# A change to a kernel

A Trainium2 kernel in raw Bass. Each change is traced through the code before it is run; then its result is given, and at the end why.

## The inputs

From the reference program:

~~~python
D_MODEL = 1024
BATCH = 1
SEQ = 256
DEPTH = 2
HEAD_DIM = 64
RWKV_DIM = 3 * D_MODEL // 8
CONV_DIM = D_MODEL // 4
ATTN_DIM = D_MODEL - RWKV_DIM - CONV_DIM
RWKV_HEADS = RWKV_DIM // HEAD_DIM
CONV_GROUPS = CONV_DIM // HEAD_DIM
ATTN_HEADS = ATTN_DIM // HEAD_DIM
DECAY_LORA = 32
ICLR_LORA = 32
VRES_LORA = 16
GATE_LORA = 64
RWKV_IN = 3 * RWKV_DIM + DECAY_LORA + ICLR_LORA + GATE_LORA
CONV_IN = 3 * CONV_DIM
ATTN_IN = 3 * ATTN_DIM
N_IN = RWKV_IN + CONV_IN + ATTN_IN
CONV_WIDTH = 3
DILATED_PATTERNS = ((128, 1), (512, 4), (2048, 16))
ATTN_BLOCK = 128
DIL_SPAN = ATTN_BLOCK * 16
ROPE_THETA = 10000.0
D_FF = 3584
N_EXPERTS = 8
TOP_K = 2
MOE_BLOCK = 128
N_DENSE = (DEPTH + 1) // 2
N_MOE = DEPTH // 2
NORM_EPS = 1e-6
GN_EPS = 64e-5
kernel_name = 'hybrid_rwkv7_shortconv_dilatedattn_moe'
~~~

The reference program's inputs, by name, type and shape:

~~~text
x: float32 [1, 256, 1024]
mix_norm: float32 [2, 1024]
w_in: float32 [2, 1024, 3200]
tshift_mu: float32 [2, 1280]
vres_w_in: float32 [1, 1024, 16]
vres_mu: float32 [1, 16]
vres_v0: float32 [1, 384]
vres_v2: float32 [1, 16, 384]
decay_w0: float32 [2, 384]
decay_w2: float32 [2, 32, 384]
iclr_a0: float32 [2, 384]
iclr_a2: float32 [2, 32, 384]
gate_g2: float32 [2, 64, 384]
k_k: float32 [2, 384]
k_a: float32 [2, 384]
r_k: float32 [2, 6, 64]
ln_x_w: float32 [2, 384]
ln_x_b: float32 [2, 384]
conv_w: float32 [2, 3, 256]
conv_out_norm: float32 [2, 4, 64]
q_norm: float32 [2, 64]
k_norm: float32 [2, 64]
attn_out_norm: float32 [2, 6, 64]
w_o: float32 [2, 1024, 1024]
ffn_norm: float32 [2, 1024]
dense_wg: float32 [1, 1024, 3584]
dense_wu: float32 [1, 1024, 3584]
dense_wd: float32 [1, 3584, 1024]
router: float32 [1, 1024, 8]
moe_wg: float32 [1, 8, 1024, 3584]
moe_wu: float32 [1, 8, 1024, 3584]
moe_wd: float32 [1, 8, 3584, 1024]
~~~

## The kernel

This version passes the check below. Parts that the changes do not touch are left out, as marked.

~~~python
from contextlib import ExitStack
import numpy as np
import concourse.bass as bass
from concourse import mybir
F32 = mybir.dt.float32
F32R = mybir.dt.float32r
I32 = mybir.dt.int32
U32 = mybir.dt.uint32
U8 = mybir.dt.uint8
ALU = mybir.AluOpType
ACT = mybir.ActivationFunctionType
AX = mybir.AxisListType
P = 128
D = 1024
T = 256
L = 2
KT = D // P
RW = 384
NRT = RW // P
HEADS = 6
HD = 64
N_IN = 3200
F = 3584
NE = 8
C = 64
NC = T // C
CW = 512
# ... lines 28 to 44 left out
PARAM_COLS = {}
# ... lines 46 to 49 left out
    PARAM_COLS[_name] = (_at, _n)
    _at += _n
N_PARAM = _at
def constant_tables():
    c = np.zeros((P, N_CONST), np.float32)
    def put(name, a):
        at, n = CONST_COLS[name]
# ... lines 57 to 82 left out
    put("iota", np.tile(i, (P, 1)))
# ... lines 84 to 93 left out
    masks = np.zeros((P, 2, 6, C), np.float32)
    for lev in range(6):
        b = 1 << lev
        near = in_chunk // (2 * b) == col // (2 * b)
        masks[:, 0, lev] = near & (in_chunk // b % 2 == 1) & (col // b % 2 == 0)
# ... lines 99 to 105 stand in the diff
        ring = ctx.enter_context(nc.sbuf_tensor("ring", [P, SLOTS, HALF], F32))
        ARENA = 26100
        arena = ctx.enter_context(nc.sbuf_tensor("arena", [P, ARENA], F32))
        mask8 = ctx.enter_context(nc.sbuf_tensor("mask8", [P, 12 * C], U8))
        EXTRA = 3072
        spare = ctx.enter_context(nc.sbuf_tensor("spare", [P, EXTRA], F32))
# ... lines 112 to 121 left out
        psum = ctx.enter_context(nc.psum_tensor("bank", [P, 8, 512], F32))
        bank = [psum[:, b, :] for b in range(8)]
# ... lines 124 to 129 left out
            def take(self, n):
                a = self.at
                self.at += n
                assert self.at <= self.size, (self.at, self.size)
                return self.ap[:, a:a + n]
        keep = Region(arena[:, :], ARENA)
        cst = keep.take(N_CONST)
        prm = keep.take(L * N_PARAM)
# ... lines 138 to 140 left out
        router_w = keep.take(KT * NE).rearrange("p (k n) -> p k n", k=KT)
        xT = keep.take(KT * T).rearrange("p (k t) -> p k t", k=KT)
        hT = keep.take(KT * T).rearrange("p (k t) -> p k t", k=KT)
        small = keep.take(320)
        rms, eps, gn_eps = small[:, 300:302], small[:, 302:303], small[:, 303:304]
        conv_rms = small[:, 304:312]
        top_gap = small[:, 160:162]
# ... lines 148 to 183 left out
        conv_tmp = over.take(T)
        tok_b = tok_all[:, 0:2 * RW]
# ... lines 186 to 193 stand in the diff
        token_gate = moe.take(4 * NE).rearrange("p (b e n) -> p b e n", b=2, e=NE)
        slot_gates = moe.take(NE).rearrange("p (e a) -> p e a", e=NE)
# ... lines 196 to 201 stand in the diff
        assert dense.at <= 22 * T + 2 * RW
        mask_in = sq_qk.rearrange("p k t -> p (k t)")[:, 0:12 * C]
# ... lines 204 to 207 left out
        def const(name, rows=P):
            at, n = CONST_COLS[name]
            return cst[0:rows, at:at + n]
# ... lines 211 to 213 left out
        def spread(ap, n):
            return ap.rearrange("p (a m) -> p a m", a=1).to_broadcast([ap.shape[0], n, ap.shape[1]])
        def stretch(ap, n):
            return ap.rearrange("p (m a) -> p m a", a=1).to_broadcast([ap.shape[0], ap.shape[1], n])
# ... lines 218 to 236 left out
        ident = const("ident")
        ones = const("ones")
# ... lines 239 to 255 left out
        rt_ready = sem("rt_ready")
# ... lines 257 to 266 left out
        h_ready = sem("h_ready")
# ... lines 268 to 321 left out
        y_out = sem("y_out")
# ... lines 323 to 335 left out
        wo_added = sem("wo_added")
# ... lines 337 to 343 left out
        logit_done = sem("logit_done")
        pe_turned = sem("pe_turned")
        act_turned = sem("act_turned")
        route_sel = sem("route_sel")
        rank_done = sem("rank_done")
        route_act = sem("route_act")
        route_exp = sem("route_exp")
        flag_ready = sem("flag_ready")
        oh_ready = sem("oh_ready")
        rows_out = sem("rows_out")
# ... lines 354 to 359 stand in the diff
        from_set = sem("from_set")
        to_set = sem("to_set")
        out_set = sem("out_set")
# ... lines 363 to 374 left out
        dve_step = sem("dve_step")
# ... lines 376 to 414 left out
        slot_of, count_of, before = [], [], []
# ... lines 416 to 426 left out
        EXPERT = [(kind, j, hf) for kind, j in ORDER for hf in range(2)]
# ... lines 428 to 437 left out
        def half_rows(slot):
            return ring[:, slot, :].rearrange("p (i c) -> p i c", i=2)
# ... lines 440 to 445 stand in the diff
        block = ctx.enter_context(nc.Block())
        @block.sync
        def _(sp):
            sp.dma_start(x_tok, x.rearrange("(b p) d -> p b d", p=P)).then_inc(x_in, 16)
            sp.dma_start(cst[:, 0:2 * P], consts[:, 0:2 * P]).then_inc(ident_in, 16)
            sp.dma_start(cst[:, 2 * P:N_CONST], consts[:, 2 * P:N_CONST]).then_inc(consts_in, 16)
            sp.dma_start(prm, params).then_inc(consts_in, 16)
# ... lines 453 to 459 left out
            def mixers_done(l):
                sp.wait_ge(y_out, l + 1)
                sp.wait_ge(att_out, NRT * (l + 1))
            for n, (kind, l, j, hf, _) in enumerate(stream):
# ... lines 464 to 469 left out
                fetch(kind, slot, w, j, hf).then_inc(ring_in[slot], 16)
            def load_expert(e, i):
                kind, j, hf = EXPERT[i]
                w = {"g": moe_wg, "u": moe_wu, "d": moe_wd}[kind]
                fetch(kind, e_slot[i], w[e], j, hf).then_inc(ring_in[e_slot[i]], 16)
            AHEAD = EXPERT.index(("d", 0, 0)) + 1
            def moe_pass(p):
# ... lines 477 to 493 left out
                for i in range(AHEAD, PER_E):
                    sp.wait_ge(lo_ready, 2 * (base + (NE - 1) * PER_E + i - SLOTS + 1))
# ... lines 496 to 502 left out
        def _(pool):
            pool_steps = [0]
            def then(ins):
                pool_steps[0] += 1
                ins.then_inc(pool_step, 1)
                pool.wait_ge(pool_step, pool_steps[0])
# ... lines 509 to 524 left out
            for l in range(L):
                pool.wait_ge(unit_done, UNIT0[l] + N_UNITS[l])
                pool.tensor_copy(by_six(inv), spread(eye, 2 * HEADS)).then_inc(inv_init, 1)
                pool.tensor_copy(by_six(invT), spread(eye, 2 * HEADS)).then_inc(inv_init, 1)
# ... lines 529 to 535 left out
            def moe_pass(p):
# ... lines 537 to 542 left out
                def add_rows(e, at1):
                    pool.wait_ge(to_set, at1 + 1)
                    pool.wait_ge(yg_kept, at1 * 2 + 2)
                    pool.indirect_dma_start(out, bass.IndirectOffsetOnAxis(to_row[:, :], 0), yg, None,
                                            compute_op=ALU.add).then_inc(rows_out, 16)
# ... lines 548 to 556 left out
            pool.wait_ge(h_out, 16)
            pool.wait_ge(out_set, 16)
# ... lines 559 to 564 left out
        def _(pe):
            def mm(out_, lhsT, rhs, start=True, stop=True):
                return pe.matmul(out_, lhsT, rhs, start=start, stop=stop)
# ... lines 568 to 589 left out
            def spread_rms(n):
                pe.wait_ge(ms_ready, n + 1)
                for b in range(2):
                    last = mm(bank[SUM_BANKS[n]][:, T + b * P:T + (b + 1) * P], rms[:, b:b + 1].to_broadcast([P, P]), ident)
                last.then_inc(rn_ready, 1)
            def norm(n):
                for k in range(KT):
                    sum_squares(n, k)
                spread_rms(n)
# ... lines 599 to 609 left out
            def project(l, place, kind, n, first, final, u):
# ... lines 611 to 622 left out
                for k in range(KT):
                    w = half_cols(slot_of[ns[k // 4]])[:, k % 4, :]
                    if u == 0:
                        pe.wait_ge(h_ready, KT * 2 * l + k + 1)
# ... lines 627 to 642 left out
            def lora_product(kind, l, banks):
                for i in range(NRT):
                    o = bank[banks[i // 2]][:, i % 2 * T:i % 2 * T + T]
                    cols = slice(i * P, (i + 1) * P)
# ... lines 647 to 667 left out
            def recurrence(l):
# ... lines 669 to 779 left out
                def state_terms(c, lhs, rhs, start, stop):
                    for h in range(HEADS):
                        e = h % 2 * HD
                        last = pe.matmul(bank[4][e:e + HD, h // 2 * HD:(h // 2 + 1) * HD], token_block(lhs, h, c),
                                         token_block(rhs, h, c), start=start and h < 2, stop=stop,
                                         skip_group_check=True)
                    return last
                def outputs(chunks, lhs, rhs, first):
                    for h in range(HEADS):
                        for c in chunks:
                            q = c % 2 * C
                            last = pe.matmul(bank[(5, 2)[c // 2]][q:q + C, h * HD:(h + 1) * HD], block_of(lhs, h, c),
                                             token_block(rhs, h, c), start=first and h == 0, stop=not first,
                                             skip_group_check=True)
# ... lines 794 to 877 left out
            def turn_probs(l, h):
# ... lines 879 to 882 left out
                for b in range(3):
                    last = pe.transpose(bank[3][:, b * P:(b + 1) * P], probs[a % 2][:, b * P:(b + 1) * P], ident)
                last.then_inc(tp_done, 1)
            def times_v(l, h):
                a = HEADS * l + h
                pe.wait_ge(tp_kept, a + 1)
                cols = slice(h * HD, (h + 1) * HD)
# ... lines 890 to 895 stand in the diff
                for i in range(NRT):
                    for b in range(2):
                        at = i % 2 * T + b * P
                        last = pe.transpose(bank[(4, 3)[i // 2]][:, at:at + P],
                                            o_tok[:, b, 2 * i:2 * i + 2, :].rearrange("p h d -> p (h d)"), ident)
                last.then_inc(ot_done, 1)
            for l in range(L):
# ... lines 903 to 944 left out
                pe.wait_ge(y_out, l + 1)
                for j in range(4):
                    for m in (2 * j, 2 * j + 1):
                        last = out_products(l, (m,), RWKV)
                    last.then_inc(wo_done, 1)
# ... lines 950 to 959 stand in the diff
                        for q in range(4):
                            pe.wait_ge(lo_ready, DENSE0 + 4 * place_of[(kind, j)] + q + 1)
# ... lines 962 to 983 left out
                    def three_w(*a):
                        return three(*a, skip_group_check=True)
                    for kind, j in ORDER:
                        if kind == "d":
                            down(j)
# ... lines 989 to 1009 stand in the diff
            mm(bank[1][:, 8:16], const("tri"), sel[:, 8:16], True, False)
            mm(bank[1][:, 8:16], ones, sel[:, 0:8], False, True)
            mm(bank[1][:, 16:24], ones, sel[:, 0:8], True, False)
            mm(bank[1][:, 16:24], ones, sel[:, 8:16], False, True).then_inc(rank_done, 1)
            def moe_pass(p):
                def slot_pairs():
                    pe.wait_ge(pairs_ready, p + 1)
                    for e in range(NE):
                        for b in range(2):
                            last_ = mm(bank[7][:, 2 * e:2 * e + 2], onehot[:, b, e, :], token_gate[:, b, e, :],
                                       b == 0, b == 1)
                    last_.then_inc(pairs_done, 1)
                def turn_slots(at1):
                    pe.wait_ge(slots_in, at1 * 16 - 16 * p)
                    for f in range(2):
                        for i in range(4):
                            k = 4 * f + i
                            last_ = pe.transpose(bank[1 + 2 * f][:, i * P:(i + 1) * P], x_slots[:, k * P:(k + 1) * P],
                                                 ident)
# ... lines 1029 to 1039 stand in the diff
                        pe.wait_ge(ac_ready, at1 * NJ + (j - 1))
                    b = bank[(0 if kind == "g" else 2) + j % 2]
# ... lines 1042 to 1066 left out
                def expert(e, at1, last_one):
# ... lines 1068 to 1078 left out
                        column_chunk("g", 0, at1 + 1)
                    if not last_one:
# ... lines 1081 to 1089 stand in the diff
                slot_pairs()
                column_chunk("u", 0, first)
                with pe.Fori(0, NE - 1) as e:
                    expert(e, e + first, False)
                expert(NE - 1, first + NE - 1, True)
# ... lines 1095 to 1100 left out
        def _(act):
            steps = [0]
            def then(ins):
                steps[0] += 1
                ins.then_inc(act_step, 1)
                act.wait_ge(act_step, steps[0])
            def copy(o, i, **kw):
                return act.activation(o, i, ACT.Copy, **kw)
# ... lines 1109 to 1112 left out
            act.dma_start(router_w, router.rearrange("(k p) n -> p k n", p=P)).then_inc(inputs_in, 16)
            for i in range(4):
                act.wait_ge(x_turned, i + 1)
                copy(xT[:, 2 * i:2 * i + 2, :].rearrange("p k t -> p (k t)"), bank[i][:, :]).then_inc(x_kept, 1)
            def high_h(n):
                for k in range(KT):
                    act.wait_ge(h_ready, KT * n + k + 1)
                    copy(h_hi[:, k, :], hT[:, k, :]).then_inc(h_high, 1)
            def split_in(l, ch):
                for q in range(4):
                    n = halves[("in", l, ch, q // 2)]
# ... lines 1124 to 1130 stand in the diff
                    ks = slice(tiles * i, tiles * (i + 1))
# ... lines 1132 to 1137 stand in the diff
            def root(n):
                act.wait_ge(hs_rec, n + 1)
# ... lines 1140 to 1153 left out
            def keep_lora(l, n, o, banks, func, bias):
                act.wait_ge(lora_done, LORA0[l] + n + 1)
                for i in range(NRT):
                    src = bank[banks[i // 2]][:, i % 2 * T:i % 2 * T + T]
# ... lines 1158 to 1162 left out
            def recurrence(l):
                def keep_tok(n, o, b):
                    act.wait_ge(tok_done, 8 * l + n + 1)
                    copy(o, bank[b][:, 0:RW]).then_inc(tok_kept, 1)
# ... lines 1167 to 1176 left out
                for lev in range(1, 6):
                    if lev >= 2:
                        keep_probs(l, lev - 2)
                    for e in range(2):
                        act.wait_ge(lt_done, 10 * l + 2 * (lev - 1) + e + 1)
                        copy(half(lt, e), bank[e][:, 0:QUAD]).then_inc(lt_kept, 1)
# ... lines 1183 to 1192 left out
                for u in range(2):
                    act.wait_ge(lv_done, 2 * l + u + 1)
                    copy(lv[:, u * RW:(u + 1) * RW], bank[u][:, 0:RW]).then_inc(lv_kept, 1)
# ... lines 1196 to 1199 left out
                copy(p1[C:P, 0:RW], bank[4][C:P, 0:RW]).then_inc(p1_kept, 1)
                act.wait_ge(p1_done, 2 * l + 2)
                copy(p1[:, RW:2 * RW], bank[5][:, 0:RW]).then_inc(p1_kept, 1)
# ... lines 1203 to 1245 left out
            def keep_probs(l, h):
                act.wait_ge(tp_done, HEADS * l + h + 1)
                copy(probs_t, bank[3][:, 0:3 * P]).then_inc(tp_kept, 1)
            def dense_split(kind, j, pieces=range(4)):
                for q in pieces:
                    n = halves[(kind, 0, j, q // 2)]
                    if q % 2 == 0:
                        act.wait_ge(ring_in[slot_of[n]], count_of[n])
                    act.wait_ge(pc_free, 4 * place_of[(kind, j)] + q + 1)
                    copy(w_hi[:, q, :], ring[:, slot_of[n], q % 2 * PIECE:(q % 2 + 1) * PIECE]).then_inc(
                        hi_ready, 1)
            def split(kind, j, at1, pieces=range(4)):
                for q in pieces:
                    c = 4 * place_of[(kind, j)] + q
                    h = c // 2
                    if q % 2 == 0:
                        act.wait_ge(ring_in[e_slot[h]], at1 * (16 * FILLS) + e_count[h])
                    act.wait_ge(pc_free, at1 * PIECES_E + (PIECES_E + c + 1))
                    raw = ring[:, e_slot[h], c % 2 * PIECE:(c % 2 + 1) * PIECE]
                    copy(w_hi[:, q, :], raw).then_inc(hi_ready, 1)
            for l in range(L):
# ... lines 1267 to 1269 left out
                for u, (_, kind, n, _, _) in enumerate(us):
# ... lines 1271 to 1291 left out
                    if (kind, n) == ("cm", 5):
                        act.wait_ge(cs_ready, l + 1)
                        then(act.activation(inv_w.rearrange("p i (c t) -> p i c t", c=NC), w65[:, :, :, 1:C + 1],
                                            ACT.Exp, scale=DECAY))
                        act.activation(w65, w65, ACT.Exp, scale=-DECAY).then_inc(w_ready, 1)
# ... lines 1297 to 1303 stand in the diff
                    def dense_silu(j):
                        act.wait_ge(pc_free, PIECES + 4 * (place_of[("g", j)] + 1))
# ... lines 1306 to 1310 left out
                    def dense_high(j):
# ... lines 1312 to 1315 left out
                        copy(da_parts(j)[0], dense_act).then_inc(da_high, 1)
                    dense_split("u", 0)
                    dense_silu(0)
                    for j in range(1, NJ):
                        dense_split("g", j)
                        dense_high(j - 1)
                        dense_split("u", j)
                        dense_silu(j)
# ... lines 1324 to 1342 stand in the diff
                        act.wait_ge(ga_done, at1 * 2 + (f + 1))
                        copy(xg_hi[:, f * CW:(f + 1) * CW], bank[1 + 2 * f][:, :]).then_inc(ga_kept, 1)
# ... lines 1345 to 1349 left out
                def turned(j, at1):
                    act.wait_ge(at_done, at1 * NJ + (j + 1))
                    copy(at_hi[:, j % 2, :], bank[6][:, :]).then_inc(at_kept, 1)
                def expert(e, at1, last_one):
# ... lines 1354 to 1368 left out
                    for hf in range(2):
                        act.activation(yg[:, hf * 512:(hf + 1) * 512], bank[4 + hf][:, :], ACT.Identity,
                                       scale=gate_e).then_inc(yg_kept, 1)
                    if not last_one:
                        split("u", 0, at1 + 1)
                        silu(0, at1 + 1)
                first = p * NE
# ... lines 1376 to 1381 stand in the diff
                    expert(e, e + first, False)
                expert(NE - 1, first + NE - 1, True)
# ... lines 1384 to 1389 left out
        def _(dve):
            steps = [0]
            def then(ins):
                steps[0] += 1
                ins.then_inc(dve_step, 1)
                dve.wait_ge(dve_step, steps[0])
            TT = dve.tensor_tensor
            TS = dve.tensor_scalar
            STT = dve.scalar_tensor_tensor
            def split_in(l, ch):
                for q in range(4):
                    n = halves[("in", l, ch, q // 2)]
                    dve.wait_ge(hi_ready, IN0[l, ch] + q + 1)
                    TT(w_lo[:, q, :], ring[:, slot_of[n], q % 2 * PIECE:(q % 2 + 1) * PIECE],
                       w_hi[:, q, :].bitcast(F32), ALU.subtract).then_inc(lo_ready, 1)
            def h_low_part(n, k):
                dve.wait_ge(h_high, KT * n + k + 1)
                TT(h_lo[:, k, :], hT[:, k, :], h_hi[:, k, :].bitcast(F32), ALU.subtract).then_inc(h_low, 1)
            def norm(n, l, gain):
                rn = bank[SUM_BANKS[n]][:, T:2 * T]
                dve.wait_ge(rt_ready, n + 1)
                dve.reciprocal(rms, rms).then_inc(ms_ready, 1)
                dve.wait_ge(rn_ready, n + 1)
                for k in range(KT):
                    STT(hT[:, k, :], xT[:, k, :], param(l, gain, k), rn, ALU.mult, ALU.mult).then_inc(h_ready, 1)
                    if n == 1 and k:
                        h_low_part(n, k - 1)
                if n == 1:
                    h_low_part(n, KT - 1)
                if n == 0:
                    dve.wait_ge(inputs_in, 16 * N_INPUTS)
                    dve.tensor_copy(mask8[:, :], mask_in).then_inc(mask_set, 1)
                dve.wait_ge(h_ready, KT * (n + 1))
# ... lines 1423 to 1431 left out
            def head_factor(n, b, first, second, ops):
                dve.wait_ge(hs_sum, n + 1)
                then(TS(head_rn[0:SEL_ROWS, :], bank[b][0:SEL_ROWS, 0:T], first, second, *ops))
                dve.reciprocal(head_rn[0:SEL_ROWS, :], head_rn[0:SEL_ROWS, :]).then_inc(hs_rec, 1)
            def recurrence(l):
# ... lines 1437 to 1482 left out
                def add_u(c):
# ... lines 1484 to 1488 left out
                    TT(by_parity(u_tok), psum[q:q + C, 6:8, 0:NRT * HD].rearrange("p e (i d) -> p e i d", i=NRT),
                       by_parity(p1), ALU.add).then_inc(u_ready, 1)
# ... lines 1491 to 1502 left out
                dve.reciprocal(conv_rms, conv_rms).then_inc(conv_ready, 1)
# ... lines 1504 to 1508 left out
                TT(o12, o12, stretch(out_ss, HD), ALU.mult).then_inc(on_ready, 1)
# ... lines 1510 to 1514 left out
                for u in range(2):
                    cols = slice(u * RW, (u + 1) * RW)
# ... lines 1517 to 1523 left out
                dve.tensor_reduce(var, sq3, AX.X, ALU.add).then_inc(gn_var, 1)
                dve.wait_ge(gn_root, l + 1)
                then(dve.reciprocal(var, var))
                TT(y3, y3, stretch(var, HD), ALU.mult).then_inc(yn_ready, 1)
# ... lines 1528 to 1533 left out
                TT(pT[:, 0:3, :], pT[:, 0:3, :], g_gate, ALU.mult).then_inc(y_out, 1)
                dve.wait_ge(y_out, l + 1)
            def largest_score(l, h):
# ... lines 1537 to 1542 left out
                if h == HEADS - 1:
                    TS(conv_rms, bank[2][:, 3 * P:3 * P + 8], 1.0 / HD, NORM_EPS, ALU.mult, ALU.add).then_inc(conv_kept, 1)
                STT(pr, bank[2][:, 0:3 * P], HD ** -0.5, const("bias"), ALU.mult, ALU.add).then_inc(sc_read, 1)
# ... lines 1546 to 1548 left out
                TS(nmax, nmax, -1.0, None, ALU.mult).then_inc(mx_ready, 1)
# ... lines 1550 to 1562 left out
            def dense_split(kind, j, pieces=range(4)):
                for q in pieces:
                    n = halves[(kind, 0, j, q // 2)]
                    dve.wait_ge(hi_ready, DENSE0 + 4 * place_of[(kind, j)] + q + 1)
                    TT(w_lo[:, q, :], ring[:, slot_of[n], q % 2 * PIECE:(q % 2 + 1) * PIECE],
                       w_hi[:, q, :].bitcast(F32), ALU.subtract).then_inc(lo_ready, 1)
            def split(kind, j, at1, pieces=range(4)):
                for q in pieces:
                    c = 4 * place_of[(kind, j)] + q
                    dve.wait_ge(hi_ready, at1 * PIECES_E + (MOE0 + c + 1))
                    raw = ring[:, e_slot[c // 2], c % 2 * PIECE:(c % 2 + 1) * PIECE]
                    TT(w_lo[:, q, :], raw, w_hi[:, q, :].bitcast(F32), ALU.subtract).then_inc(lo_ready, 1)
# ... lines 1575 to 1578 left out
            for l in range(L):
                norm(2 * l, l, "mix_norm")
# ... lines 1581 to 1586 stand in the diff
                for i in range(6):
                    last = STT(pT[:, 16 + i, :], pT[:, 16 + i, :], param(l, "q_g" if i < 3 else "k_g"),
# ... lines 1589 to 1596 left out
                TT(qk, qk, sq_qk, ALU.add).then_inc(rope_ready, 1)
# ... lines 1598 to 1612 left out
                        last = dve.tensor_tensor_scan(w65[:, i, c, 1:C + 1], const("ones")[:, 0:C],
                                                      sig_w[:, i, c * C:(c + 1) * C], 0.0, ALU.mult, ALU.add)
# ... lines 1615 to 1638 left out
                dve.reciprocal(head_rn[0:SEL_ROWS, :], head_rn[0:SEL_ROWS, :]).then_inc(hs_rec, 1)
# ... lines 1640 to 1662 left out
                for j in range(4):
                    dve.wait_ge(wo_done, 4 * l + j + 1)
                    two = xT[:, 2 * j:2 * j + 2, :]
                    TT(two, two, bank[WO_BANKS[j]][:, :].rearrange("p (k t) -> p k t", k=2), ALU.add).then_inc(
                        wo_added, 1)
                    if j in (1, 2):
                        pieces = range(2 * j - 2, 2 * j)
                        if l:
                            split("g", 0, 0, pieces)
# ... lines 1672 to 1679 stand in the diff
                        if j:
                            dve.wait_ge(da_low, j)
                        for i in range(2):
                            cs = slice(i * 512, (i + 1) * 512)
                            last = TT(dense_act[:, cs], dense_sil[:, cs], bank[2 + i][:, :], ALU.mult)
                        last.then_inc(da_ready, 1)
                    def dense_low(j):
                        dve.wait_ge(da_ready, j + 1)
                        dve.wait_ge(da_high, j + 1)
                        TT(da_parts(j)[1], dense_act, da_parts(j)[0].bitcast(F32), ALU.subtract).then_inc(da_low, 1)
# ... lines 1690 to 1702 left out
                    for i in range(4):
                        TT(xT[:, 2 * i:2 * i + 2, :], xT[:, 2 * i:2 * i + 2, :],
                           bank[4 + i][:, :].rearrange("p (k t) -> p k t", k=2), ALU.add).then_inc(x_ffn, 1)
                    dve.wait_ge(x_ffn, 4)
            def cols(at, n=16):
                return small[:, at:at + n]
            def per(ap):
# ... lines 1710 to 1720 stand in the diff
                then(STT(per(cand), per(cand), float(NE), iota8, ALU.mult, ALU.add))
                then(dve.tensor_reduce(at_, per(cand), AX.X, ALU.min))
                then(TT(per(hot), iota8, stretch(at_, NE), ALU.is_equal))
            largest(top1, first)
# ... lines 1725 to 1732 stand in the diff
            then(STT(others, bank[1][:, 0:16], -2.0, others, ALU.mult, ALU.add))
            then(TT(rank, sel, others, ALU.mult))
            then(TT(rank, others, rank, ALU.subtract))
            TT(rank, rank, bank[1][:, 0:16], ALU.add)
            then(dve.tensor_reduce(cmax, bank[1][:, 16:24], AX.X, ALU.max))
            TS(flag[:, :], cmax, float(P), None, ALU.is_gt).then_inc(flag_ready, 1)
            dve.wait_ge(flag_ready, 1)
            def work_out_gates():
                dve.wait_ge(route_exp, 1)
                then(TS(g1, e2, 1.0, None, ALU.add))
                then(dve.reciprocal(g1, g1))
                then(TT(g2, e2, g1, ALU.mult))
                then(TT(per(gates), per(first), stretch(g1, NE), ALU.mult))
# ... lines 1746 to 1761 stand in the diff
                        fs = slice(f * CW, (f + 1) * CW)
                        TT(xg_lo[:, fs], bank[1 + 2 * f][:, :], xg_hi[:, fs].bitcast(F32), ALU.subtract).then_inc(
                            ga_low, 1)
# ... lines 1765 to 1770 left out
                def turned(j, at1):
                    dve.wait_ge(at_kept, at1 * NJ + (j + 1))
                    TT(at_lo[:, j % 2, :], bank[6][:, :], at_hi[:, j % 2, :].bitcast(F32), ALU.subtract).then_inc(
                        at_low, 1)
                def expert(e, at1, last_one):
# ... lines 1776 to 1787 left out
                    dve.tensor_copy(gate_e, slot_gates[:, e, :]).then_inc(gate_ready, 1)
                    split("d", NJ - 1, at1, range(0, TURN_AT))
                    turned(NJ - 1, at1)
                    split("d", NJ - 1, at1, range(TURN_AT, 4))
                    if not last_one:
                        gathered(at1 + 1)
                        split("g", 0, at1 + 1)
# ... lines 1795 to 1803 stand in the diff
                dve.tensor_copy(slot_token[:, :, 0], pairs[:, :, 0]).then_inc(index_ready, 1)
                dve.tensor_copy(slot_gates[:, :, 0], pairs[:, :, 1])
                dve.wait_ge(index_ready, p + 1)
                with dve.Fori(0, NE - 1) as e:
                    expert(e, e + first, False)
# ... lines 1809 to 1814 left out
def kernel(**inputs):
# ... lines 1816 to 1821 left out
        return np.concatenate([v, v], axis=1).reshape(L, P, 1)
# ... lines 1823 to 1830 left out
    assert params.shape[2] == N_PARAM
    consts, masks = constant_tables()
    arrays = {
        "x": a["x"][0], "consts": consts, "masks": masks,
        "params": np.ascontiguousarray(params.transpose(1, 0, 2)).reshape(P, L * N_PARAM),
# ... lines 1836 to 1842 stand in the diff
    for name, v in arrays.items():
        v = np.ascontiguousarray(v)
        feed["in_" + name] = v
        aps.append(nc.dram_tensor("in_" + name, v.shape, mybir.dt.from_np(v.dtype), kind="ExternalInput").ap())
    result = nc.dram_tensor(_OUT, (T, D), F32, kind="ExternalOutput").ap()
    h_rows = nc.dram_tensor("h_rows", (T, D), F32, kind="Internal").ap()
# ... lines 1849 to 1851 left out
~~~

## The check

Each version is built for the chip and then run in the instruction-level simulator with its race detector on. The run must end, and the outputs must be finite and agree with the reference within bounds. A version can fail by a data race, a semaphore race, a deadlock, NaN or inf, wrong values, a read of memory that it has not written, or a refusal by the build. The simulator fills memory that was never written with NaN and refuses most reads of bytes that still belong to an earlier tile. The race detector takes semaphore waits and drains, with what follows from them, as order. Queue order serves between TensorE's matmuls and transposes, except in the row-tile case below; on another engine it does not order a compute instruction's write after an earlier compute instruction's read, whatever the distance. It also counts as data races, when nothing orders them, two engines on one PSUM bank and 32-partition quadrant, reads included; two matmuls from different row tiles of one tiling mode into one bank and quadrant; and two Pool instructions in which different Q7 cores both read or both write the same 16 partitions, the cores being counted from each operand's start partition. A wait on an engine's compute instruction covers its earlier compute instructions. Most reads of SBUF or PSUM bytes last written under another tensor's name are refused, padding included.

## Change 1, to the kernel above

~~~diff
--- before.py
+++ after.py
@@ -99,7 +99,7 @@
         masks[:, 1, lev] = near & (in_chunk // b % 2 == 0) & (col // b % 2 == 1)
     return c, masks.reshape(P, -1)
 def decoder_trunk(nc, x, consts, masks, params, lora, vres_v2, w_in, vres_w, w_o, dense_wg, dense_wu, dense_wd,
-                  router, moe_wg, moe_wu, moe_wd, h_rows, out):
+                  router, gains, moe_wg, moe_wu, moe_wd, h_rows, out):
     with ExitStack() as ctx:
         def sem(name):
             return ctx.enter_context(nc.semaphore(name))
@@ -186,8 +186,6 @@
         tok_k = hT.rearrange("p k t -> p (k t)")[:, 0:2 * RW]
         u_tok, y_cross, y_tok = lv, lt, p1
         moe = Region(arena[:, phase:ARENA], ARENA - phase)
-        x_tok = moe.take(2 * D).rearrange("p (b d) -> p b d", b=2)
-        h_tok = moe.take(2 * D).rearrange("p (b d) -> p b d", b=2)
         onehot = moe.take(2 * NE * P).rearrange("p (b e s) -> p b e s", b=2, e=NE)
         x_slots = moe.take(D)
         yg = moe.take(D)
@@ -196,6 +194,11 @@
         gate_e = moe.take(1)
         act_b = [moe.take(CW) for _ in range(2)]
         sil_b = [moe.take(CW) for _ in range(2)]
+        hot_first = moe.take(2 * P).rearrange("p (b s) -> p b s", b=2)
+        moe.take(max(0, 22 * T - moe.at))
+        x_tok = moe.take(2 * D).rearrange("p (b d) -> p b d", b=2)
+        h_tok = moe.take(2 * D).rearrange("p (b d) -> p b d", b=2)
+        gain_rows = spare[:, 0:D]
         dense = Region(arena[:, phase:ARENA], ARENA - phase)
         dense_sil = dense.take(4 * T)
         dense_act = dense.take(4 * T)
@@ -354,6 +357,10 @@
         h_out = sem("h_out")
         slots_in = sem("slots_in")
         pairs_ready = sem("pairs_ready")
+        gain_in = sem("gain_in")
+        router_set = sem("router_set")
+        ht_ready = sem("ht_ready")
+        hot_ready = sem("hot_ready")
         pairs_done = sem("pairs_done")
         index_ready = sem("index_ready")
         gate_ready = sem("gate_ready")
@@ -440,6 +447,7 @@
         SUM_BANKS = (7, 5, 3, 5)
         WO_BANKS = (0, 1, 6, 7)
         TURN_AT = 2
+        ROWS_BANKS = ((2, 3), (4, 0))
         N_INPUTS = 5
         RWKV = range(0, NRT)
         y_tiles = [0, 1, 2, 10, 11, 16, 17, 18]
@@ -890,6 +898,21 @@
                 mm(bank[3][:, 384:448], probs_t[:, 0:P], v_att[:, 0, cols])
                 mm(bank[3][:, 448:512], probs_t[:, P:2 * P], v_att[:, 0, cols], True, False)
                 mm(bank[3][:, 448:512], probs_t[:, 2 * P:3 * P], v_att[:, 1, cols], False, True).then_inc(pv_done, 1)
+            def turn_rows(i):
+                pe.wait_ge(wo_added, 4 * (L - 1) + i + 1)
+                for k in (2 * i, 2 * i + 1):
+                    for b in range(2):
+                        last = pe.transpose(bank[ROWS_BANKS[k // 4][b]][:, k % 4 * P:(k % 4 + 1) * P],
+                                            xT[:, k, b * P:(b + 1) * P], ident)
+                if i % 2:
+                    last.then_inc(pe_turned, 1)
+                pe.wait_ge(router_set, 1)
+                for k in ((), range(4), (4, 5), (6, 7))[i]:
+                    for b in range(2):
+                        last = pe.matmul(bank[1][:, b * NE:(b + 1) * NE], xT[:, k, b * P:(b + 1) * P], router_w[:, k, :],
+                                         start=k == b == 0, stop=k == KT - 1, skip_group_check=True)
+                if i == 3:
+                    last.then_inc(logit_done, 1)
             def turn_output(l):
                 pe.wait_ge(on_ready, l + 1)
                 pe.wait_ge(o_ready, HEADS * l + HEADS)
@@ -950,10 +973,14 @@
                     if j:
                         sum_squares(2 * l + 1, 2 * j - 2)
                         sum_squares(2 * l + 1, 2 * j - 1)
+                        if l:
+                            turn_rows(j - 1)
+                if l:
+                    turn_rows(3)
                 sum_squares(2 * l + 1, KT - 2)
                 sum_squares(2 * l + 1, KT - 1)
-                spread_rms(2 * l + 1)
                 if l == 0:
+                    spread_rms(1)
                     def columns(kind, j):
                         if j:
                             pe.wait_ge(ds_done if kind == "g" else da_ready, j)
@@ -989,21 +1016,6 @@
                         else:
                             columns(kind, j)
                     norm(2)
-            for b in range(2):
-                for k in range(KT):
-                    if b == 0:
-                        pe.wait_ge(h_ready, KT * (2 * L - 1) + k + 1)
-                    last = mm(bank[0][:, b * NE:(b + 1) * NE], hT[:, k, b * P:(b + 1) * P], router_w[:, k, :],
-                              k == 0, k == KT - 1)
-            last.then_inc(logit_done, 1)
-            for f in range(8):
-                src, b, hf = (hT, xT)[f // 4], f // 2 % 2, f % 2
-                if f >= 4:
-                    pe.wait_ge(act_turned, f - 3)
-                for i in range(4):
-                    last = pe.transpose(bank[4 + f % 4][:, i * P:(i + 1) * P], src[:, 4 * hf + i, b * P:(b + 1) * P],
-                                        ident)
-                last.then_inc(pe_turned, 1)
             sel = small[:, 0:16]
             pe.wait_ge(route_sel, 1)
             mm(bank[1][:, 0:8], const("tri"), sel[:, 0:8])
@@ -1029,11 +1041,13 @@
                         last_.then_inc(ga_done, 1)
                 def gather(e, at1):
                     for f in range(2):
+                        if p == 0:
+                            pe.wait_ge(ht_ready, f + 1)
                         for i in range(4):
                             k = 4 * f + i
                             for b in range(2):
                                 last_ = mm(bank[1 + 2 * f][:, i * P:(i + 1) * P], h_tok[:, b, k * P:(k + 1) * P],
-                                           onehot[:, b, e, :], b == 0, b == 1)
+                                           onehot[:, b, e, :] if p else hot_first[:, b, :], b == 0, b == 1)
                         last_.then_inc(ga_done, 1)
                 def column_chunk(kind, j, at1):
                     if j >= 2:
@@ -1081,9 +1095,10 @@
                         column_chunk("u", 0, at1 + 1)
                         pe.wait_ge(yg_kept, at1 * 2 + 2)
                 first = p * NE
-                pe.wait_ge(oh_ready, p + 1)
-                if p == 0:
-                    pe.wait_ge(act_turned, 4)
+                if p:
+                    pe.wait_ge(oh_ready, p + 1)
+                else:
+                    pe.wait_ge(hot_ready, 1)
                 gather(0, first)
                 pe.wait_ge(ga_low, first * 2 + 2)
                 column_chunk("g", 0, first)
@@ -1124,7 +1139,11 @@
                     if q % 2 == 0:
                         act.wait_ge(ring_in[slot_of[n]], count_of[n])
                     copy(w_hi[:, q, :], ring[:, slot_of[n], q % 2 * PIECE:(q % 2 + 1) * PIECE]).then_inc(hi_ready, 1)
-            def norm(n, ready, between=None):
+            def keep_rows(hf):
+                act.wait_ge(pe_turned, hf + 1)
+                for b in range(2):
+                    copy(x_tok[:, b, 512 * hf:512 * (hf + 1)], bank[ROWS_BANKS[hf][b]][:, :]).then_inc(act_turned, 1)
+            def norm(n, ready, between=None, then_keep=None):
                 done, base, tiles = ready
                 for i in range(KT // tiles):
                     act.wait_ge(done, base + i + 1)
@@ -1132,6 +1151,8 @@
                     act.activation(hT[:, ks, :], xT[:, ks, :], ACT.Square).then_inc(sq_ready, tiles)
                     if between and i in (1, 2):
                         between(range(2 * i - 2, 2 * i))
+                if then_keep:
+                    then_keep()
                 act.wait_ge(ss_ready, n + 1)
                 act.wait_ge(eps_set, 1)
                 act.activation(rms, bank[SUM_BANKS[n]][:, 0:2], ACT.Sqrt, bias=eps, scale=1.0 / D).then_inc(rt_ready, 1)
@@ -1297,7 +1318,11 @@
                     if (kind, n) == ("cm", 12):
                         root(2 * l + 1)
                 recurrence(l)
-                norm(2 * l + 1, (wo_added, 4 * l, 2), lambda pieces: split("g", 0, 0, pieces) if l else dense_split("g", 0, pieces))
+                if l:
+                    act.wait_ge(y_out, L)
+                    act.dma_start(gain_rows, gains).then_inc(gain_in, 16)
+                norm(2 * l + 1, (wo_added, 4 * l, 2), lambda pieces: split("g", 0, 0, pieces) if l else dense_split("g", 0, pieces),
+                     (lambda: keep_rows(0)) if l else None)
                 if l == 0:
                     high_h(1)
                 if l == 0:
@@ -1324,19 +1349,14 @@
                         dense_split("d", j - 1)
                     dense_high(NJ - 1)
                     dense_split("d", NJ - 1)
-            for f in range(8):
-                dst, b, hf = (h_tok, x_tok)[f // 4], f // 2 % 2, f % 2
-                act.wait_ge(pe_turned, f + 1)
-                copy(dst[:, b, 512 * hf:512 * (hf + 1)], bank[4 + f % 4][:, :]).then_inc(act_turned, 1)
-                if f == 3:
-                    act.wait_ge(act_turned, 4)
-                    act.dma_start(h_rows.rearrange("(b p) d -> p b d", p=P), h_tok).then_inc(h_out, 16)
-                if f == 7:
-                    act.wait_ge(act_turned, 8)
-                    act.dma_start(out.rearrange("(b p) d -> p b d", p=P), x_tok).then_inc(out_set, 16)
-                if f == 3:
-                    act.wait_ge(route_act, 1)
-                    act.activation(top_gap, top_gap, ACT.Exp).then_inc(route_exp, 1)
+            keep_rows(1)
+            act.wait_ge(route_act, 1)
+            act.activation(top_gap, top_gap, ACT.Exp).then_inc(route_exp, 1)
+            def write_rows():
+                act.wait_ge(ht_ready, 2)
+                act.dma_start(h_rows.rearrange("(b p) d -> p b d", p=P), h_tok).then_inc(h_out, 16)
+                act.wait_ge(act_turned, 4)
+                act.dma_start(out.rearrange("(b p) d -> p b d", p=P), x_tok).then_inc(out_set, 16)
             def moe_pass(p):
                 def gathered(at1):
                     for f in range(2):
@@ -1376,6 +1396,8 @@
                 gathered(first)
                 if p:
                     split("g", 0, first)
+                else:
+                    write_rows()
                 split("u", 0, first)
                 silu(0, first)
                 with act.Fori(0, NE - 1) as e:
@@ -1581,6 +1603,9 @@
                 rT, kT, vT = pT[:, 0:3, :], pT[:, 3:6, :], pT[:, 6:9, :]
                 for k in range(KT):
                     h_low_part(2 * l, k)
+                if l:
+                    gain0 = N_PARAM * l + PARAM_COLS["ffn_norm"][0]
+                    TT(router_w, router_w, stretch(prm[:, gain0:gain0 + KT], NE), ALU.mult).then_inc(router_set, 1)
                 head_factor(2 * l, 4, 1.0 / HD, NORM_EPS, (ALU.mult, ALU.add))
                 split_in(l, 2)
                 dve.wait_ge(hs_bc, 2 * l + 1)
@@ -1672,8 +1697,8 @@
                         else:
                             dense_split("g", 0, pieces)
                 dve.wait_ge(wo_added, 4 * l + 4)
-                norm(2 * l + 1, l, "ffn_norm")
                 if l == 0:
+                    norm(1, 0, "ffn_norm")
                     def dense_multiply(j):
                         dve.wait_ge(ds_done, j + 1)
                         dve.wait_ge(pc_free, PIECES + 4 * (place_of[("u", j)] + 1))
@@ -1710,11 +1735,11 @@
                 return ap.rearrange("p (b e) -> p b e", b=2)
             sel, logits, first, second, cand, gates = (cols(16 * n) for n in range(6))
             top1, top2, at_, g1, g2 = (cols(128 + 2 * n, 2) for n in range(5))
-            rank, cmax = cols(144), cols(162, 1)
+            rank, cmax, rank_first = cols(144), cols(162, 1), cols(164, 2)
             e2 = top_gap
             iota8 = spread(const("iota")[:, 0:NE], 2)
             dve.wait_ge(logit_done, 1)
-            then(TS(logits, bank[0][:, 0:16], 1.0, None, ALU.mult))
+            then(TS(logits, bank[1][:, 0:16], 1.0, None, ALU.mult))
             def largest(value, hot):
                 then(dve.tensor_reduce(value, per(logits), AX.X, ALU.max))
                 then(TT(per(cand), per(logits), stretch(value, NE), ALU.not_equal))
@@ -1725,8 +1750,23 @@
             then(STT(logits, first, -3e38, logits, ALU.mult, ALU.add))
             largest(top2, second)
             TT(sel, first, second, ALU.add).then_inc(route_sel, 1)
-            TT(e2, top2, top1, ALU.subtract).then_inc(route_act, 1)
+            then(TT(e2, top2, top1, ALU.subtract))
+            dve.wait_ge(rt_ready, 4)
+            then(dve.reciprocal(rms, rms))
+            TT(e2, e2, rms, ALU.mult).then_inc(route_act, 1)
+            def normal_rows(hf):
+                dve.wait_ge(act_turned, 2 * hf + 2)
+                hs = slice(hf * CW, (hf + 1) * CW)
+                for b in range(2):
+                    last = STT(h_tok[:, b, hs], x_tok[:, b, hs], rms[:, b:b + 1], gain_rows[:, hs], ALU.mult, ALU.mult)
+                last.then_inc(ht_ready, 1)
+            dve.wait_ge(gain_in, 16)
+            normal_rows(0)
             dve.wait_ge(rank_done, 1)
+            then(STT(rank_first, per(bank[1][:, 0:16])[:, :, 0], 1.0, per(sel)[:, :, 0], ALU.add, ALU.mult))
+            STT(hot_first, spread(const("iota"), 2), 1.0, stretch(rank_first, P), ALU.add,
+                ALU.is_equal).then_inc(hot_ready, 1)
+            normal_rows(1)
             others = cand
             counts = bank[1][:, 16:24].rearrange("p (b e) -> p b e", b=1).to_broadcast([P, 2, NE])
             then(TT(per(others), counts, stretch(const("token"), NE), ALU.add))
@@ -1746,16 +1786,15 @@
                 then(TT(per(cand), per(second), stretch(g2, NE), ALU.mult))
                 then(TT(gates, gates, cand, ALU.add))
             def moe_pass(p):
-                if p:
-                    then(TS(rank, rank, -float(P), None, ALU.add))
-                hot16 = onehot.rearrange("p b e s -> p (b e) s")
-                TT(hot16, spread(const("iota"), 2 * NE), stretch(rank, P), ALU.is_equal).then_inc(oh_ready, 1)
-                dve.wait_ge(oh_ready, p + 1)
-                if p == 0:
-                    work_out_gates()
-                    TS(token_gate[:, :, :, 0], stretch(const("token"), NE), 1.0, None, ALU.mult)
-                    then(TS(token_gate[:, :, :, 1], per(gates), 1.0, None, ALU.mult))
-                dve.memset(gate_e, 0.0).then_inc(pairs_ready, 1)
+                def place_tokens():
+                    hot16 = onehot.rearrange("p b e s -> p (b e) s")
+                    TT(hot16, spread(const("iota"), 2 * NE), stretch(rank, P), ALU.is_equal).then_inc(oh_ready, 1)
+                    dve.wait_ge(oh_ready, p + 1)
+                    if p == 0:
+                        work_out_gates()
+                        TS(token_gate[:, :, :, 0], stretch(const("token"), NE), 1.0, None, ALU.mult)
+                        then(TS(token_gate[:, :, :, 1], per(gates), 1.0, None, ALU.mult))
+                    dve.memset(gate_e, 0.0).then_inc(pairs_ready, 1)
                 def gathered(at1):
                     for f in range(2):
                         dve.wait_ge(ga_kept, at1 * 2 + (f + 1))
@@ -1795,9 +1834,14 @@
                         split("u", 0, at1 + 1)
                     dve.wait_ge(yg_kept, at1 * 2 + 2)
                 first = p * NE
-                gathered(first)
                 if p:
+                    then(TS(rank, rank, -float(P), None, ALU.add))
+                    place_tokens()
+                    gathered(first)
                     split("g", 0, first)
+                else:
+                    gathered(first)
+                    place_tokens()
                 split("u", 0, first)
                 dve.wait_ge(pairs_done, p + 1)
                 pairs = bank[7][:, 0:2 * NE].rearrange("p (e n) -> p e n", e=NE)
@@ -1836,7 +1880,7 @@
         "lora": np.concatenate([a["decay_w2"], a["iclr_a2"], a["gate_g2"]], axis=1),
         "vres_v2": a["vres_v2"][0], "w_in": a["w_in"], "vres_w": a["vres_w_in"][0], "w_o": a["w_o"],
         "dense_wg": a["dense_wg"], "dense_wu": a["dense_wu"], "dense_wd": a["dense_wd"],
-        "router": a["router"][0], "moe_wg": a["moe_wg"][0], "moe_wu": a["moe_wu"][0], "moe_wd": a["moe_wd"][0],
+        "router": a["router"][0], "gains": np.tile(a["ffn_norm"][L - 1], (P, 1)), "moe_wg": a["moe_wg"][0], "moe_wu": a["moe_wu"][0], "moe_wd": a["moe_wd"][0],
     }
     nc = bacc.Bacc("TRN2", target_bir_lowering=False, num_devices=1, dynamic_dma_scratch_size=1024)
     feed, aps = {}, []
~~~

### Trace

1. The hunks, in order.
 - A `gains` argument is added.
 - `x_tok`/`h_tok` move to the end of the `moe` region. `hot_first` (256 columns) is new, and `gain_rows` is `spare[:, 0:D]`.
 - New semaphores are `gain_in`, `router_set`, `ht_ready` and `hot_ready`. `ROWS_BANKS = ((2, 3), (4, 0))` is new.
 - PE: `turn_rows` (transposes of `xT`, logits into bank 1) goes into the output-product loop of layer 1. `spread_rms(3)` and the old logits and transposes go.
 - PE: `gather` reads `hot_first` in pass 0 and waits `ht_ready`. The first gather waits `hot_ready` in place of `oh_ready`/`act_turned`.
 - ACT: `keep_rows`, the gain DMA and `write_rows`.
 - DVE: `router_w` is scaled, logits come from bank 1, `rms` scales the gap, `normal_rows` and `hot_first` are new, and `place_tokens` moves after `gathered` in pass 0.
 - Host: `gains` is tiled to (128, 1024).

2. Layout. `onehot` 2048, `x_slots` 1024, `yg` 1024, `token_gate` 32, `slot_gates` 8, `gate_e` 1, `act_b` 1024, `sil_b` 1024 and `hot_first` 256 give at least 6441 columns, more than 22*256 = 5632, so the filler take is 0. `x_tok` therefore starts at about 6441 and lies past `pT`, which `out_products` still reads through `y_tiles` (largest 18). Growth is 256 columns. What else lies at those columns, at the initial load too, is in left-out lines, as are the users of `spare`.

3. Can the transposes or logits overwrite unread output products? `WO_BANKS = (0, 1, 6, 7)`. `turn_rows(0)` waits `wo_added` 5 and writes banks 2 and 3, with no logits. `turn_rows(1)` waits 6, by which time DVE has read banks 0 and 1; logits for k = 0..3 then go to bank 1. `turn_rows(2)` waits 7 and writes banks 4 and 0. Bank 5 holds the sums of squares. The products for j = 2 and 3 go to banks 6 and 7, so these writes are disjoint.

4. Logit accumulation: `start=k == b == 0` is true only for k = 0, b = 0. That clears the bits of bank 1; the b = 1 columns then find clear bits and overwrite, as the Trainium skill's PSUM page states for groups with disjoint columns. Later k add. Sixteen matmuls fill 16 columns correctly.

5. Algebra: logits become x·(g·W) without the per-token factor. A positive factor does not alter top-1 or top-2, and `TT(e2, e2, rms, ALU.mult)` restores it in the gap. `rms` column b holds token b*128+p. ACT's root for n = 3 raises `rt_ready` to 4, and DVE waits 4 before `reciprocal`, completed through `then`. `router_w` is loaded under `inputs_in`, which DVE awaited in `norm(0)`; PE waits `router_set` 1.

6. Rows: `keep_rows(0)` waits `pe_turned` 1, raised at i = 1 after k = 0..3 of both blocks. `keep_rows(1)` waits 2, raised at i = 3. `act_turned` reaches 2, then 4. `normal_rows(0)` waits 2 and `normal_rows(1)` waits 4. STT reads `x_tok`, a [P,1] scalar and `gain_rows`, all SBUF; `gain_in` 16 is awaited. Shapes are [128, 512].

7. Deadlock? PE gathers after `hot_ready` and `ht_ready`. ACT copies after `ga_done`. DVE then raises `ga_low` in `gathered(0)` and only afterwards runs `place_tokens`, raising `pairs_ready`. PE reaches `slot_pairs` after `column_chunk("g", 0, first)`, which needs only the gather and the earlier split. ACT's Exp precedes its `gathered`, so `route_exp` arrives. `write_rows` waits `ht_ready` 2 and `act_turned` 4, both raised before. No cycle appears.

8. `hot_first`: `rank_first = (rank + 1) * sel`, compared with iota + 1. Unselected tokens give 0, which matches no slot. Tokens of expert 0 get their index, as pass 0 needs. The read `per(bank[1][:, 0:16])[:, :, 0]` takes columns 0 and 8. `stretch(rank_first, P)` is [P, 2, P], matching `hot_first`. This is sound.

9. Who still needs bank 1 when the gather begins? PE writes ranks and counts with `mm(bank[1][:, 0:8], ...)` through `mm(bank[1][:, 16:24], ...)`, the last raising `rank_done`. After `rank_done`, DVE runs in this order: `STT(rank_first, ...)`, `STT(hot_first, ...).then_inc(hot_ready, 1)`, `normal_rows(1)`, then `counts = bank[1][:, 16:24]...` read by `then(TT(per(others), counts, ...))`, `STT(others, bank[1][:, 0:16], ...)`, `TT(rank, rank, bank[1][:, 0:16], ALU.add)` and `tensor_reduce(cmax, bank[1][:, 16:24], ...)`. Four reads of bank 1 therefore follow the `hot_ready` increment.

10. What does PE do on `hot_ready`? It runs `pe.wait_ge(hot_ready, 1)`, then `gather(0, first)`. At f = 0 the added wait is `ht_ready` 1, which `normal_rows(0)` met before `rank_done` was even awaited. The target is `bank[1 + 2 * f][:, i * P:(i + 1) * P]`, i.e. bank 1, columns 0..511 for i = 0..3, over the ranks and counts. The wait for `ht_ready` 2 comes only at f = 1, for bank 3. The earlier version waited `oh_ready` 1, raised after every rank read; that wait now applies only `if p:`.

11. Could another wait close it? `route_sel` and `rank_done` lie earlier. A `flag_ready` wait ahead of the call to `moe_pass(0)` would order it, since `flag` is computed after the reads; the call on PE is left out. The flag serves the decision on a further pass, and the printed lines show no such wait before the first gather. The Trainium skill's PSUM page states that a TensorE write and a VectorE read in one bank and quadrant collide without arbitration. The gather can start while DVE is still in `normal_rows(1)`, so the reads may even see gathered values as ranks.

12. Remaining places: the token blocks and gates keep their waits, and `oh_ready` is raised once per pass. Weighing the finds, the unseen layout in step 2 is only possible trouble. The gather into bank 1 against the later rank and count reads is unordered on the printed lines, and the race detector should report it ahead of any wrong value. A data race is forecast.

Verdict before the run: it fails with a data race (chance of passing: 7 in 100).

### Result

The version failed with a data race.

~~~text
PsumBankConflict: PSUM bank conflict (core 0): PE WRITE(bank) and the earlier DVE READ(bank) both use PSUM bank 1, partitions 0-31, and nothing orders them: the earlier instruction is DVE instruction #556 and engine PE is only synchronized with DVE instructions through #553.
Prior Instruction I-12703 : DVE TensorTensor out=[dt.float32@arena_set+8330:[[26100, 128], [1, 16]]] in=[dt.float32@bank_set+528:[[4096, 128], [0, 2], [1, 8]], dt.float32@arena_set+1856:[[26100, 128], [1, 2], [0, 8]]] op=AluOpType.add  update:S[dve_step]++1
Current Instruction I-6250 :  PE Matmult wait:S[ht_ready]>=1 out=[dt.float32@bank_set+512:[[4096, 128], [1, 128]]] in=[dt.float32@arena_set+14771:[[26100, 128], [1, 128]], dt.float32@arena_set+17075:[[26100, 128], [1, 128]]] start_tensor_calc=True stop_tensor_calc=False tile_size=(128, 128) tile_position=(0, 0) 
~~~

## Trying a fix

Steps 9 and 10 found it: I-6250 is the first gather matmul into bank 1, and DVE #556 is the `counts` read at `bank_set+528`; PE knows DVE only through #553. Ranks and counts need another bank; bank 7 is next written after `pairs_ready`.

~~~diff
--- before.py
+++ after.py
@@ -1019,9 +1019,9 @@
             sel = small[:, 0:16]
             pe.wait_ge(route_sel, 1)
-            mm(bank[1][:, 0:8], const("tri"), sel[:, 0:8])
-            mm(bank[1][:, 8:16], const("tri"), sel[:, 8:16], True, False)
-            mm(bank[1][:, 8:16], ones, sel[:, 0:8], False, True)
-            mm(bank[1][:, 16:24], ones, sel[:, 0:8], True, False)
-            mm(bank[1][:, 16:24], ones, sel[:, 8:16], False, True).then_inc(rank_done, 1)
+            mm(bank[7][:, 0:8], const("tri"), sel[:, 0:8])
+            mm(bank[7][:, 8:16], const("tri"), sel[:, 8:16], True, False)
+            mm(bank[7][:, 8:16], ones, sel[:, 0:8], False, True)
+            mm(bank[7][:, 16:24], ones, sel[:, 0:8], True, False)
+            mm(bank[7][:, 16:24], ones, sel[:, 8:16], False, True).then_inc(rank_done, 1)
             def moe_pass(p):
                 def slot_pairs():
@@ -1764,16 +1764,16 @@
             normal_rows(0)
             dve.wait_ge(rank_done, 1)
-            then(STT(rank_first, per(bank[1][:, 0:16])[:, :, 0], 1.0, per(sel)[:, :, 0], ALU.add, ALU.mult))
+            then(STT(rank_first, per(bank[7][:, 0:16])[:, :, 0], 1.0, per(sel)[:, :, 0], ALU.add, ALU.mult))
             STT(hot_first, spread(const("iota"), 2), 1.0, stretch(rank_first, P), ALU.add,
                 ALU.is_equal).then_inc(hot_ready, 1)
             normal_rows(1)
             others = cand
-            counts = bank[1][:, 16:24].rearrange("p (b e) -> p b e", b=1).to_broadcast([P, 2, NE])
+            counts = bank[7][:, 16:24].rearrange("p (b e) -> p b e", b=1).to_broadcast([P, 2, NE])
             then(TT(per(others), counts, stretch(const("token"), NE), ALU.add))
-            then(STT(others, bank[1][:, 0:16], -2.0, others, ALU.mult, ALU.add))
+            then(STT(others, bank[7][:, 0:16], -2.0, others, ALU.mult, ALU.add))
             then(TT(rank, sel, others, ALU.mult))
             then(TT(rank, others, rank, ALU.subtract))
-            TT(rank, rank, bank[1][:, 0:16], ALU.add)
-            then(dve.tensor_reduce(cmax, bank[1][:, 16:24], AX.X, ALU.max))
+            TT(rank, rank, bank[7][:, 0:16], ALU.add)
+            then(dve.tensor_reduce(cmax, bank[7][:, 16:24], AX.X, ALU.max))
             TS(flag[:, :], cmax, float(P), None, ALU.is_gt).then_inc(flag_ready, 1)
             dve.wait_ge(flag_ready, 1)
~~~

The gather's bank 1 then holds only logits, whose read precedes `route_sel`. Bank 7's last output products are read before `wo_added` 8, which `turn_rows(3)` awaits, and `slot_pairs` writes it only after `pairs_ready`, raised behind every rank and count read. No count or space total changes. The main risk is a later fault that this stop hid, likely in left-out users of the moved buffers or of bank 7; a pass is the likelier outcome. Chance of passing: 77 in 100.

The patched version passed the check.

The run confirms that with ranks and counts in bank 7 the check finds no fault; the patched version was not run on a chip. The patch cures the fault: no wait is added, and the early first gather stays. Moving the `hot_ready` increment behind the last rank and count read would also do, so another bank is not strictly needed, but the first gather would then start only behind those reads. That no left-out line writes bank 7 in between rests on the run.

## Why change 1 failed

The deciding rule is on the Trainium skill's PSUM page: two engines on one bank and quadrant need a semaphore between them. Before the change, the first gather's wait for `oh_ready` gave it, since that increment came after every rank and count read. A chip can be harmed: by that page colliding reads mostly return wrong data and the run ends in status 1004, and by the code a gather finishing earlier would replace ranks and counts.

The trace in hindsight. The forecast was right, and for the real cause: steps 9 and 10 decided it, by setting the four reads of bank 1 after `hot_ready` against a gather whose matmuls into bank 1 wait for nothing later. The recount of step 2 gives 6441 columns, and the message agrees: `arena_set+14771` plus 256 for `hot_first` plus 2048 for `x_tok` gives 17075, the start of `h_tok`. Step 11 left open a wait on `flag_ready` before the pass; the result settles that none orders the pair. Steps 2 and 7 rested partly on left-out lines (users of those columns and of `spare`, the PE expert loop); the patched version keeps both arrangements and passes, so the check raises neither. No second fault showed.

To carry over. When a wait is replaced by an earlier one so that work can start sooner, list every access that the old wait covered to the bytes, or to the PSUM bank and quadrants, about to be used. Check for each that the new wait or another one still orders it, or that the two no longer share the place.
